# A change to a kernel

A Trainium2 kernel in raw Bass. Each change is traced through the code before it is run; then its result is given, and at the end why.

## The inputs

From the reference program:

~~~python
D_MODEL = 1024
BATCH = 1
SEQ = 256
DEPTH = 2
CHUNK = 64
PLE_DIM = 256
EPS = 1e-6
N_EVEN = (DEPTH + 1) // 2
N_ODD = DEPTH // 2
MIX_WIDTH = D_MODEL
A_HEADS = 8
A_HEAD_DIM = MIX_WIDTH // 2 // A_HEADS
A_WIDTH = A_HEADS * A_HEAD_DIM
GMLP_BLOCK = 128
B_WIDTH = MIX_WIDTH - A_WIDTH
CONV_W = 3
AB_IN = 2 * A_WIDTH + 3 * B_WIDTH
C_HEAD_DIM = 128
C_HEADS = D_MODEL // C_HEAD_DIM
C_WIDTH = C_HEADS * C_HEAD_DIM
D_FF = ((8 * D_MODEL // 3 + 127) // 128) * 128
N_EXPERTS = 8
TOP_K = 2
E_FF = 7 * D_MODEL // 2
kernel_name = "hybrid_gmlp_shortconv_hgrn2_moe_trunk"
_drawn_inputs = setup_inputs
def setup_inputs(seed: int = 0) -> dict:
    key = jax.random.key(seed)
    ks = iter(jax.random.split(key, 32))
    f32 = jnp.float32
    def nrm(shape, scale):
        return jax.random.normal(next(ks), shape, f32) * scale
    return {
        "x": nrm((BATCH, SEQ, D_MODEL), 1.0),
        "p": nrm((DEPTH, BATCH, SEQ, PLE_DIM), 1.0),
        "norm_g": 1.0 + nrm((DEPTH, 4, D_MODEL), 0.1),
        "w_in_ab": nrm((N_EVEN, D_MODEL, AB_IN), D_MODEL ** -0.5),
        "a_ln_g": 1.0 + nrm((N_EVEN, A_WIDTH), 0.1),
        "a_ln_b": nrm((N_EVEN, A_WIDTH), 0.1),
        "a_ws": nrm((N_EVEN, A_HEADS, GMLP_BLOCK, GMLP_BLOCK), GMLP_BLOCK ** -0.5),
        "a_bs": 1.0 + nrm((N_EVEN, A_HEADS, GMLP_BLOCK), 0.1),
        "b_conv": nrm((N_EVEN, CONV_W, B_WIDTH), CONV_W ** -0.5),
        "w_out_ab": nrm((N_EVEN, MIX_WIDTH, D_MODEL), MIX_WIDTH ** -0.5),
        "ffn_w_gu": nrm((N_EVEN, D_MODEL, 2 * D_FF), D_MODEL ** -0.5),
        "ffn_w_down": nrm((N_EVEN, D_FF, D_MODEL), D_FF ** -0.5),
        "w_in_c": nrm((N_ODD, D_MODEL, 4 * C_WIDTH), D_MODEL ** -0.5),
        "lb_param": nrm((DEPTH, C_WIDTH), 0.5),
        "c_onorm_g": 1.0 + nrm((N_ODD, C_WIDTH), 0.1),
        "w_out_c": nrm((N_ODD, C_WIDTH, D_MODEL), C_WIDTH ** -0.5),
        "w_router": nrm((N_ODD, D_MODEL, N_EXPERTS), D_MODEL ** -0.5),
        "b_router": nrm((N_ODD, N_EXPERTS), 0.01),
        "e_w_gu": nrm((N_ODD, N_EXPERTS, D_MODEL, 2 * E_FF), D_MODEL ** -0.5),
        "e_w_down": nrm((N_ODD, N_EXPERTS, E_FF, D_MODEL), E_FF ** -0.5),
        "ple_w_proj": nrm((DEPTH, PLE_DIM, D_MODEL), PLE_DIM ** -0.5),
        "ple_w_gate": nrm((DEPTH, D_MODEL, D_MODEL), D_MODEL ** -0.5),
    }
def setup_inputs(seed=0):
    import zlib
    import numpy as np
    out = dict(_drawn_inputs(seed))
    spreads = {}
    factors = {}
    for name, (base, spread) in spreads.items():
        noise = np.random.default_rng([zlib.crc32(name.encode()), seed]).standard_normal(out[name].shape)
        drawn = base * np.exp(spread * noise) if base else spread * noise
        out[name] = __import__('jax').numpy.asarray(drawn.astype(out[name].dtype))
    for name, factor in factors.items():
        out[name] = (out[name] * factor).astype(out[name].dtype)
    return out
~~~

## The kernel

This version passes the check below. Parts that the changes do not touch are left out, as marked.

~~~python
from contextlib import ExitStack
import concourse.bass as bass
from concourse import mybir
ALU = mybir.AluOpType
ACT = mybir.ActivationFunctionType
AXX = mybir.AxisListType.X
F32 = mybir.dt.float32
F32R = mybir.dt.float32r
BF16 = mybir.dt.bfloat16
I32 = mybir.dt.int32
U8 = mybir.dt.uint8
P = 128
RING = 6
# ... lines 14 to 16 left out
N = 512
EPS = 1e-6
V_N00, V_N02, V_N10, V_N12, V_LB0, V_LB1, V_ABS, V_CONV, V_ON, V_COLS = 0, 8, 16, 24, 32, 40, 48, 56, 68, 76
def trunk(nc, x_d, pT_d, columns_d, norm_g, w_in_ab, a_ln_g, a_ln_b, wsT_d, w_out_ab, ffn_w_gu,
          ffn_w_down, w_in_c, c_onorm_g, w_out_c, w_router, b_router, e_w_gu, e_w_down,
          ple_w_proj, ple_w_gate, out_d):
    _, SEQ, D = x_d.shape
    T = SEQ // P
    KT = D // P
    HK = KT // 2
    FF = ffn_w_down.shape[1]
    FB = FF // 256
# ... lines 29 to 37 left out
    HEADS, HD = 8, 128
# ... lines 39 to 41 left out
    G_OUT = G_AB + 2 * 5
    G_FFN = G_OUT + 4
    G_PLE0 = G_FFN + 3 * FB
# ... lines 45 to 47 left out
    assert G_MOE % RING == 0 and ITEM % RING == 0 and G_MOE % RAW == 0
    with ExitStack() as ctx:
        def sb(name, shape, dt=F32):
            return ctx.enter_context(nc.sbuf_tensor(name, shape, dt))
        def sem(name):
            return ctx.enter_context(nc.semaphore(name))
        raw = sb("raw", [P, RAW, GW])
        w_hi = sb("w_hi", [P, RING, GW], F32R)
        w_lo = sb("w_lo", [P, RING, GW], F32R)
# ... lines 57 to 61 left out
        hT_hi = sb("hT_hi", [P, N], F32R)
        hT_lo = sb("hT_lo", [P, N], F32R)
        he = sb("he", [P, MAIN])
        SC = sb("SC", [P, 9 * 1024 + 8])
        ident = sb("ident", [P, P])
        ident16 = sb("ident16", [P, P], BF16)
        ones = sb("ones", [P, P], BF16)
        before = sb("before", [P, P], BF16)
# ... lines 70 to 80 left out
        means = sb("means", [P, 8 * T])
        exponent = sb("exponent", [P, 1])
        rt = sb("rt", [P, 384])
        marks_cur = sb("marks_cur", [P, 4 + 2 * T])
        marks = marks_cur[:, 0:4]
        cur = marks_cur[:, 4:4 + 2 * T].rearrange("p (k t) -> p k t", k=2)
        PS = ctx.enter_context(nc.psum_tensor("PS", [P, 8, N], F32))
        def area(k, n=1):
            return SC[:, 1024 * k:1024 * (k + n)]
        av = area(0).rearrange("p (t n) -> p t n", t=T)
        xb = area(1).rearrange("p (t n) -> p t n", t=T)
        bg = area(2).rearrange("p (t n) -> p t n", t=T)
        wsT = area(4).rearrange("p (h i) -> p h i", h=AH)
        lng = SC[:, 5 * 1024:5 * 1024 + AW]
        lnb = SC[:, 5 * 1024 + AW:6 * 1024]
        vc = area(6).rearrange("p (t n) -> p t n", t=T)
        sq = area(7).rearrange("p (t n) -> p t n", t=T)
        cT = SC[:, 8 * 1024:8 * 1024 + HK * (SEQ + 2)].rearrange("p (k s) -> p k s", k=HK)
        conv = area(5).rearrange("p (k s) -> p k s", k=HK)
        ybT = area(7).rearrange("p (k s) -> p k s", k=HK)
        uu = xn[:, 0, :].rearrange("p (t n) -> p t n", t=T)
        ya = xn[:, 1, :].rearrange("p (t n) -> p t n", t=T)
        yg = (area(5).rearrange("p (c n) -> p c n", c=2), area(8).rearrange("p (c n) -> p c n", c=2))
        PAIRS = (FB - 3) // 2 - 1
        hT_views = tuple(v[:, :].rearrange("p (k c) -> p k c", c=P) for v in (hT_hi, hT_lo))
# ... lines 106 to 111 stand in the diff
        pT_in = SC[:, 4 * 1024 + 512:5 * 1024]
        embeds = (area(6, 2).rearrange("p (t c n) -> p t c n", t=T, c=2),
                  area(0, 2).rearrange("p (t c n) -> p t c n", t=T, c=2))
        yx = xn[:, :, :].rearrange("p t (c n) -> p t c n", c=2)
        qT = area(0, 2).rearrange("p (h s) -> p h s", h=HEADS)
        kT = area(2, 2).rearrange("p (h s) -> p h s", h=HEADS)
        attn = area(4, 2).rearrange("p (h t n) -> p h t n", h=HEADS, t=T)
        attx = area(6).rearrange("p (h n) -> p h n", h=HEADS)
        iv = area(7, 2).rearrange("p (t n) -> p t n", t=T)
        f_nat = area(4, 2).rearrange("p (t n) -> p t n", t=T)
        q_nat = area(7, 2).rearrange("p (t n) -> p t n", t=T)
        fT = xn[:, :, :].rearrange("p t n -> p (t n)").rearrange("p (h s) -> p h s", h=HEADS)
        tot = area(6)
        oo = area(0, 2).rearrange("p (t n) -> p t n", t=T)
        osq = (junk[:, :].bitcast(F32), area(3))
        gg = xn
        x_cols = area(0, 2).rearrange("p (t k c) -> p t k c", t=T, k=KT)
        acc = area(0, 2).rearrange("p (t n) -> p t n", t=T)
        yo = area(0)
        xg_rows = area(1)
        ROWS = 2 * SEQ
        ybuf = nc.dram_tensor("ybuf", [ROWS + P, D], F32).ap()
        xbuf = nc.dram_tensor("xbuf", [SEQ, D], F32).ap()
        spare = seg[:, :, :].rearrange("p k n -> p (k n)").bitcast(F32)
        row = spare[:, 0:T * (ITEMS + 2)].rearrange("p (t j) -> p t j", t=T)
# ... lines 137 to 147 left out
        moved_at = SC[:, 4 * 1024 + T * P + T * P // 2:4 * 1024 + 2 * T * P]
        sel = SC[:, 4 * 1024:4 * 1024 + T * P].rearrange("p (t c) -> p t c", t=T)
        sel16 = SC[:, 4 * 1024 + T * P:4 * 1024 + T * P + T * P // 2].bitcast(BF16).rearrange("p (t c) -> p t c", t=T)
        x_half = [sem(f"x_half{h}") for h in range(2)]
        x_full = sem("x_full1")
        raw_full = [(sem(f"raw_full{i}a"), sem(f"raw_full{i}b")) for i in range(RING)]
        hi_done, lo_done, used = sem("hi_done"), sem("lo_done"), sem("used")
        onorm_full = sem("onorm_full")
        gain_full, gain_free = sem("gain_full"), sem("gain_free")
        columns_full, router_full, ws_full, ln_full, p_full = (
            sem("columns_full"), sem("router_full"), sem("ws_full"), sem("ln_full"), sem("p_full"))
        consts, seg_in = sem("consts"), sem("seg_in")
        s_wsE = sem("wsT_ready")
        columns_by_dve, columns_by_act = sem("columns_by_dve"), sem("columns_by_act")
        wr_scaled, total_done = sem("wr_scaled"), sem("total_done")
        xT_psum, xT_act, xT_ready = sem("xT_psum"), sem("xT_act"), sem("xT_ready")
        xn_ready = sem("xn_ready")
        ss_ready, rstd_ready = sem("ss_ready"), sem("rstd_ready")
        mean_ready, y_rstd_ready = sem("mean_ready"), sem("y_rstd_ready")
        y_squared = sem("y_squared")
        x_ready, y_half = sem("x_ready"), sem("y_half")
        v_gelu, vn_ready, xb_ready, c_ready, bg_ready, u_ready = (
            sem("v_gelu"), sem("vn_ready"), sem("xb_ready"), sem("c_ready"), sem("bg_ready"), sem("u_ready"))
        cT_psum, cT_ready, bgT_psum, yb_ready, gm_done, ya_ready = (
            sem("cT_psum"), sem("cT_ready"), sem("bgT_psum"), sem("yb_ready"), sem("gm_done"), sem("ya_ready"))
        yT_psum, ybT_ready, yb_act, ya_act, yaT_ready = sem("yT_psum"), sem("ybT_ready"), sem("yb_act"), sem("ya_act"), sem("yaT_ready")
# ... lines 174 to 180 stand in the diff
            sem("fT_psum"), sem("fT_act"), sem("k_ready"), sem("qT_psum"), sem("qT_act"))
        qk_ready, at_done, attn_ready, gate_half = sem("qk_ready"), sem("at_done"), sem("attn_ready"), sem("gate_half")
        o_done, o_sq, o_ready = sem("o_done"), sem("o_sq"), sem("o_ready")
        met, fifth_done = sem("met"), sem("fifth_done")
        exp_ask, exp_done = sem("exp_ask"), sem("exp_done")
        lg_done, lg_max, lg_exp, sel_cnt, cnt_done, table_ready = (
            sem("lg_done"), sem("lg_max"), sem("lg_exp"), sem("sel_cnt"), sem("cnt_done"), sem("table_ready"))
        sel_ready, tsel_psum, selT_ready = sem("sel_ready"), sem("tsel_psum"), sem("selT_ready")
        gat_done, xg_act, xg_ready = sem("gathered"), sem("xg_act"), sem("xg_ready")
        ye_rest = sem("ye_rest")
        go_act, go_dve = sem("go_act"), sem("go_dve")
        ye_act, sc_done, acc_done = sem("ye_act"), sem("scattered"), sem("acc_done")
        x_stored, src_ready, x_rows, rows_held = sem("x_stored"), sem("src_ready"), sem("x_rows"), sem("rows_held")
        rows_zero, rows_psum, dst_ready, y_evac, rows_written, y_loaded, y_seen = (
            sem("rows_zero"), sem("rows_psum"), sem("dst_ready"), sem("y_evac"), sem("rows_written"), sem("y_loaded"),
            sem("y_seen"))
        rank_ready, acc_scaled = sem("rank_ready"), sem("acc_scaled")
        dve_step, pool_step = sem("dve_step"), sem("pool_step")
        stored = sem("stored")
        more_raw = [area(k, 2) for k in (2, 5, 7)]
        def raw_slot(g):
            return g % RAW if g < G_MOE else g % RING
        def raw_part(g, s):
            k = raw_slot(g)
            return raw[:, k, s * HW:(s + 1) * HW] if k < RAW else more_raw[k - RAW][:, s * HW:(s + 1) * HW]
        def raw_count(g, turns):
            if g < G_MOE:
                return turns * (16 * RING // RAW) + 16 * (g // RAW + 1)
            return turns * 16 + 16 * ((g - G_MOE) // RING + 1 + (G_MOE // RAW if g % RING < RAW else 0))
# ... lines 210 to 233 left out
        def _(sp):
            def load(g, src, turns=0, first=False):
                back = RAW if g < G_MOE or first else RING
                for s in range(2):
                    part = slice(s * HW, (s + 1) * HW)
                    if g >= RAW:
                        free = lo_done if g < G_MOE or first else used
                        sp.wait_ge(free, turns * 2 * RING + (2 * (g - back) + s + 1))
# ... lines 242 to 261 left out
            with sp.Fori(0, (FB - 1) // 2) as it:
                for j in range(2):
                    load_gu(G_FFN + 2 + 3 * j, 2 * it + j + 1, it)
                    load_down(G_FFN + 4 + 3 * j, 2 * it + j, it)
            load_down(G_PLE0 - 1, FB - 1)
# ... lines 267 to 283 left out
            def unit_gu(g, e, u, turns, first=False):
                for q in range(4):
                    if first and q == RAW:
                        sp.wait_ge(o_ready, T)
                    src = e_w_gu[bass.ds(e, 1), bass.ds(u * 4 + q, 1), :, :]
                    load(g + q, src.rearrange("e g p n -> p (e g n)"), turns, first and q < RAW)
            def unit_down(g, e, u, turns):
                for j in range(2):
                    for s in range(2):
                        src = dn[bass.ds(e, 1), bass.ds(u * (N * D) + (2 * j + s) * P * D, P * D)]
                        sp.wait_ge(used, turns * 2 * RING + (2 * (g + j - RING) + s + 1))
# ... lines 295 to 327 left out
        def _(pool):
# ... lines 329 to 333 left out
            step(pool.memset(ident[:, :], 0.0))
            step(pool.affine_select(out=ident[:, :], in_=ident[:, :], compare_op=ALU.not_equal, fill=1.0, base=0,
# ... lines 336 to 413 left out
            pool.wait_ge(used, last_item * (EU * 2 * RING) + (2 * (G_MOE + ITEM - 4)))
# ... lines 415 to 419 left out
        def _(pe):
# ... lines 421 to 426 left out
            def part(g, s, t, pair, h, first, last):
                for j in (2 * s, 2 * s + 1):
                    r = slice(j * N, (j + 1) * N)
                    tok = slice(t * P, (t + 1) * P)
                    m = split_matmul(PS[:, banks_of[pair][t], :], xT_hi[:, HK * h + j, tok], xT_lo[:, HK * h + j, tok],
                                     w_hi[:, g % RING, r], w_lo[:, g % RING, r],
                                     first and j == 0, last and j == HK - 1)
                return m
            def half_granule(g, pair, h, first, last, turns=0):
                for s in range(2):
                    pe.wait_ge(lo_done, turns * 2 * RING + (2 * g + s + 1))
                    for t in range(T):
                        m = part(g, s, t, pair, h, first, last)
                    m.then_inc(used, 1)
            def seg(g, pair, h, t, first, last, ready=None, closing=False, turns=0):
                if ready is not None:
                    pe.wait_ge(xT_ready, 2 * (ready + t) + h + 1)
                for s in range(2):
                    if t == 0:
                        pe.wait_ge(lo_done, turns * 2 * RING + (2 * g + s + 1))
                    m = part(g, s, t, pair, h, first, last)
                    if t == T - 1:
                        m.then_inc(used, 1)
# ... lines 450 to 452 left out
            def tile_by_tile(granules, ready, turn=(), closing=False, turns=0):
                for t in range(T):
                    for g, pair, h, first, last in granules:
                        if g == granules[-1][0] and t < len(turn):
                            turn[t]()
                        seg(g, pair, h, t, first, last, ready, closing and last, turns)
            def turn_half(src, t, b, final=False):
                for j in range(HK):
                    kt = HK * b + j
                    m = pe.transpose(PS[:, tile_bank(t, final) + b, j * P:(j + 1) * P], src[:, t, kt * P:(kt + 1) * P],
                                     ident[:, :])
# ... lines 464 to 490 left out
            for k in range(HK):
                for t in range(T):
                    c = (k % 2) * SEQ + t * P
                    m = pe.transpose(PS[:, 2 + k // 2, c:c + P], xb[:, t, k * P:(k + 1) * P], ident[:, :])
# ... lines 495 to 498 left out
            for k in range(HK):
                for t in range(T):
                    c = (k % 2) * SEQ + t * P
                    m = pe.transpose(PS[:, 4 + k // 2, c:c + P], bg[:, t, k * P:(k + 1) * P], ident[:, :])
            m.then_inc(bgT_psum, 1)
            half_granule(G_AB + 9, 0, 0, False, True)
            pe.wait_ge(s_wsE, 1)
            pe.wait_ge(vn_ready, 1)
            pe.wait_ge(cT_ready, 1)
            for h in range(AH):
                o = PS[:, 2 + h // 4, (h % 4) * P:(h % 4 + 1) * P].rearrange("p (t d) -> p t d", t=T)
                m = pe.matmul(o, wsT[:, h, :], vc[:, :, h * AD:(h + 1) * AD], start=True, stop=True,
                              skip_group_check=True)
            m.then_inc(gm_done, 1)
            pe.wait_ge(yb_ready, 1)
            seg(G_OUT, OUT, 1, 0, True, False)
            seg(G_OUT + 1, OUT + 1, 1, 0, True, False)
            pe.wait_ge(ya_ready, 1)
            for k in range(HK):
                for t in range(T):
                    c = (k % 2) * SEQ + t * P
                    m = pe.transpose(PS[:, k // 2, c:c + P], ya[:, t, k * P:(k + 1) * P], ident[:, :])
            m.then_inc(yT_psum, 1)
            seg(G_OUT, OUT, 1, 1, True, False)
            pe.wait_ge(yaT_ready, 1)
            seg(G_OUT + 2, OUT, 0, 0, False, True, closing=True)
            seg(G_OUT + 3, OUT + 1, 0, 0, False, True, closing=True)
            seg(G_OUT + 1, OUT + 1, 1, 1, True, False)
            seg(G_OUT + 2, OUT, 0, 1, False, True)
            turn_x(0, 0)
            seg(G_OUT + 3, OUT + 1, 0, 1, False, True)
# ... lines 530 to 543 stand in the diff
                                    w_hi[:, g % RING, w], w_lo[:, g % RING, w], start, stop)
            def down_half(g, r, turns=0, first=False):
                pe.wait_ge(lo_done, turns * 2 * RING + (2 * g + r + 1))
                for c in range(2):
                    for t in range(T):
                        m = down_part(g, r, c, t, first and r == 0, False)
                m.then_inc(used, 1)
            def ffn_down(g, n, turns=0, first=False):
                pe.wait_ge(hT_ready, n)
                for r in range(2):
                    down_half(g, r, turns, first)
            def ffn_last(g, n):
                pe.wait_ge(hT_ready, n)
                pe.wait_ge(lo_done, 2 * g + 2)
                for t in range(T):
                    for c in range(2):
                        for r in range(2):
                            m = down_part(g, r, c, t, False, r == 1, hT_last)
                            if t == T - 1 and c == 1:
                                m.then_inc(used, 1)
                        if not (t == T - 1 and c == 1):
                            m.then_inc(y_half, 1)
            def gu_seg(k, t):
                seg(G_FFN + k, k // 2, k % 2, t, k % 2 == 0, k % 2 == 1, T)
            for k in range(3):
                gu_seg(k, 0)
            turn_x(0, 1)
# ... lines 571 to 587 stand in the diff
            for j in range(2):
                ffn_block(j, PAIRS - 1)
            ffn_block(0, PAIRS)
# ... lines 591 to 597 stand in the diff
                pe.wait_ge(lo_done, turns * 2 * RING + (2 * g + kk + 1))
                for c in range(2):
                    for t in range(T):
                        a_hi, a_lo = (v[:, kk * T + t, :] for v in pT_split[layer])
                        w = slice(kk * D + c * N, kk * D + (c + 1) * N)
                        m = split_matmul(PS[:, embed_banks[layer][2 * c + t], :], a_hi, a_lo,
                                         w_hi[:, g % RING, w], w_lo[:, g % RING, w], kk == 0, kk == 1)
                if counts[kk]:
                    m.then_inc(used, counts[kk])
            def ple_gate(g, stage, xt, following, final, turns=0):
                pair = OUT_FINAL if final else OUT
                tile_by_tile([(g + j, pair + j // 2, j % 2, j % 2 == 0, j % 2 == 1) for j in range(4)],
                             xt, [lambda: turn_x(stage, 1, final)] + following, True, turns)
            pe.wait_ge(pT_ready, 1)
            proj_half(0, G_PLE0, 0)
            turn_x(1, 0)
            proj_half(0, G_PLE0, 1)
            ple_gate(G_PLE0 + 1, 1, 2 * T, [lambda: turn_x(2, 0)], False)
            def proj(n, evac=None):
                c, h = n // 2, n % 2
                if evac:
                    pe.wait_ge(*evac)
                half_granule(G_INC + n, c % 2, h, h == 0, h == 1)
            def proj_part(n, s):
                h = n % 2
# ... lines 623 to 625 left out
                m.then_inc(used, 1)
            def proj_quarter(n, s, t):
# ... lines 628 to 631 left out
                if t == T - 1:
                    m.then_inc(used, 1)
            def turn_heads(src, signal):
                for hd in range(HEADS):
                    for t in range(T):
                        c = (hd % 2) * SEQ + t * P
                        m = pe.transpose(PS[:, 4 + hd // 2, c:c + P], src[:, t, hd * P:(hd + 1) * P], ident[:, :])
# ... lines 639 to 776 left out
            def turn_xg(n):
                pe.wait_ge(x_rows, n * 16)
                for k in range(KT):
                    m = pe.transpose(PS[:, 6 + k // HK, (k % HK) * P:(k % HK) * P + CAP], xg_rows[0:CAP, k * P:(k + 1) * P],
                                     ident[0:CAP, 0:CAP])
# ... lines 782 to 799 left out
            def unit_gu(g, turns, sides=(0, 1), quarters=False):
                for side in sides:
                    for k in range(KT):
# ... lines 803 to 810 left out
                        if j % 2:
                            m.then_inc(used, 1)
            def unit_turn(n):
                pe.wait_ge(h_ready, n)
                for b in range(3):
                    for a in range(0, P, 32):
                        m = pe.matmul(PS[a:a + 32, 2, b * P:(b + 1) * P], hh[:, b * P + a:b * P + a + 32], ident[:, :],
                                      start=True, stop=True, skip_group_check=True)
                m.then_inc(hT_psum, 1)
# ... lines 820 to 826 left out
            def unit_down(g, n, turns, first=False):
                pe.wait_ge(hT_ready, n)
                for j in range(2):
                    for r in range(2):
                        landed(g + j, r, turns)
                        for c in range(2):
                            m = down_round(g, j, r, c, first and j == 0 and r == 0, True)
                        m.then_inc(used, 1)
            def last_down(g, n, turns):
                pe.wait_ge(hT_ready, n)
                for j, r, c in ((0, 0, 0), (0, 0, 1), (0, 1, 0), (0, 1, 1), (1, 0, 0), (1, 1, 0), (1, 0, 1), (1, 1, 1)):
# ... lines 838 to 840 left out
                    if c == 1:
                        m.then_inc(used, 1)
                    elif j == 1 and r == 1:
                        m.then_inc(y_half, 1)
            def item(i, last, first=False):
                if first:
                    pe.wait_ge(silu_done, FB + 1)
                    unit_gu(G_MOE + 4, 0, (0,))
                    unit_turn(FB + 1)
# ... lines 850 to 858 left out
                unit_down(G_MOE + 8, i * EU + (FB + 1), i * EU, True)
                unit_turn(i * EU + (FB + 2))
                if not last:
                    turn_xg(i + 1)
                with pe.Fori(1, EU - 1 if last else EU) as u:
# ... lines 864 to 866 left out
                    unit_down(G_MOE + 8, i * EU + u + (FB + 1), i * EU + u)
                    unit_turn(i * EU + u + (FB + 2))
                if last:
# ... lines 870 to 872 left out
                    last_down(G_MOE + ITEM - 2, i * EU + (FB + EU), i * EU)
# ... lines 874 to 906 left out
        def _(act):
            def hi(g, turns=0):
                for s in range(2):
                    part = slice(s * HW, (s + 1) * HW)
                    if g >= RING:
                        act.wait_ge(used, turns * 2 * RING + (2 * (g - RING) + s + 1))
                    act.wait_ge(raw_full[raw_slot(g)][s], raw_count(g, turns))
                    act.activation(w_hi[:, g % RING, part], raw_part(g, s), ACT.Copy).then_inc(hi_done, 1)
            def product(g, turns=0):
                act.wait_ge(used, turns * 2 * RING + 2 * g)
# ... lines 917 to 919 left out
            def xT_half(t, n, v, b, final=False):
                act.wait_ge(xT_psum, 2 * T * n + 2 * t + b + 1)
                if v is None:
                    act.activation(xT_hi[:, HK * b:HK * (b + 1), t * P:(t + 1) * P],
                                   PS[:, tile_bank(t, final) + b, :].rearrange("p (k c) -> p k c", k=HK),
                                   ACT.Copy).then_inc(xT_act, 1)
                    return
                for j in range(HK):
                    kt, src = HK * b + j, PS[:, tile_bank(t, final) + b, j * P:(j + 1) * P]
                    m = act.activation(xT_hi[:, kt, t * P:(t + 1) * P], src, ACT.Copy,
# ... lines 930 to 953 left out
            act.activation(sg[:, 0:1], ones[:, 0:1], ACT.Copy)
# ... lines 955 to 962 left out
            for k in range(KT):
                m = act.activation(wr[:, k, :], wr[:, k, :], ACT.Copy, scale=vcol[:, V_N12 + k:V_N12 + k + 1])
# ... lines 965 to 972 left out
            by_tile(xb, PS[:, 2:4, :], ACT.Copy, 0, xb_ready)
            his(9, 12)
            product(G_AB + 8)
            by_tile(bg, PS[:, 6:8, :], ACT.Copy, 0, bg_ready)
            act.wait_ge(cT_psum, 1)
            act.activation(cT[:, :, 2:SEQ + 2], PS[:, 2:4, :].rearrange("p b (k s) -> p (b k) s", k=2),
                           ACT.Copy).then_inc(cT_ready, 1)
            hi(12)
            product(G_AB + 9)
            act.wait_ge(ybT_ready, 1)
            act.activation(xT_hi[:, HK:KT, :], ybT, ACT.Copy).then_inc(yb_act, 1)
            product(G_AB + 10)
            by_tile(uu, PS[:, 0:2, :], ACT.Gelu_apprx_tanh, 0, u_ready)
            hi(13)
            act.wait_ge(yT_psum, 1)
            act.activation(xT_hi[:, 0:HK, :], PS[:, 0:2, :].rearrange("p b (k s) -> p (b k) s", k=2),
                           ACT.Copy).then_inc(ya_act, 1)
            his(14, 16)
            for c in range(2):
                act.wait_ge(y_half, Y_OUT + c + 1)
                square_psum(0, c)
            his(16, 18)
            xT(0, 1, V_N02)
            for c in range(2):
                product(G_OUT + 3 + c)
                square_psum(1, c)
            square_x(0)
            his(18, 20)
            xT(1, 1, V_N02)
            square_x(1)
            def silu(b):
                for t in range(T):
# ... lines 1005 to 1029 stand in the diff
                product(G_FFN + 10 + 3 * j, it)
                silu(3 + j)
                hi(29 + 3 * j, it)
# ... lines 1033 to 1044 stand in the diff
            def gate(t, c, final=False):
                act.activation(embeds[1 if final else 0][:, t, c, :], PS[:, tile_bank(t, final) + c, :], ACT.Sigmoid).then_inc(gate_act, 1)
            product(G_PLE0 - 2)
            pT(1)
            for c in range(2):
                act.wait_ge(y_half, Y_FFN + c + 1)
                square_psum(0, c)
            act.wait_ge(y_half, Y_FFN + 3)
            square_psum(1, 0)
            product(G_PLE0)
            square_psum(1, 1)
            xT(0, 2, None)
            his(51, 52)
            product(G_PLE0 + 1)
            xT(1, 2, None)
            his(52, 54)
            for t in range(T):
                if t:
                    his(54, 56)
                for c in range(2):
                    if t == 0:
                        act.wait_ge(y_half, Y_PLE0 + c + 1)
                    else:
                        product(G_PLE0 + 3 + 2 * c)
                    gate(t, c)
# ... lines 1070 to 1074 left out
            by_tile(f_nat[:, :, 0:N], PS[:, 0:2, :], ACT.Copy, 2, f_evac)
            his(59, 61)
            product(G_INC + 4)
            by_tile(f_nat[:, :, N:D], PS[:, 2:4, :], ACT.Copy, 2, f_evac)
            his(61, 62)
            product(G_INC + 6)
            by_tile(q_nat[:, :, 0:N], PS[:, 0:2, :], ACT.Copy, 2, q_evac)
# ... lines 1082 to 1087 left out
            by_tile(q_nat[:, :, N:D], PS[:, 2:4, :], ACT.Copy, 2, q_evac)
# ... lines 1089 to 1095 left out
            by_tile(iv[:, :, 0:N], PS[:, 0:2, :], ACT.Copy, 2, i_evac)
            hi(67)
            product(G_INC + 12)
            by_tile(iv[:, :, N:D], PS[:, 2:4, :], ACT.Copy, 2, i_evac)
            act.wait_ge(at_done, 6)
            act.wait_ge(met, 1)
            for a in range(0, P, 32):
                c = a // 2
                m = act.activation(attn[a:a + 16, :, :, a + 16:a + 32].rearrange("p h t n -> p (h t) n"),
                                   PS[a:a + 16, level_bank(5):level_bank(5) + 2, :].rearrange(
                                       "p b (g n) -> p (b g) n", n=P // 2)[:, :, c:c + 16], ACT.Copy)
# ... lines 1107 to 1109 left out
            for a in range(0, P, P // 2):
                c = a // 2
                act.activation(attn[a:a + 32, :, :, a + 32:a + 64].rearrange("p h t n -> p (h t) n"),
                               PS[a:a + 32, level_bank(6):level_bank(6) + 2, :].rearrange(
                                   "p b (g n) -> p (b g) n", n=P // 2)[:, :, c:c + 32], ACT.Copy)
            act.wait_ge(at_done, 8)
            act.activation(attn[0:P // 2, :, :, P // 2:P].rearrange("p h t n -> p (h t) n"),
                           PS[0:P // 2, level_bank(7):level_bank(7) + 2, :].rearrange("p b (g n) -> p (b g) n", n=P // 2),
                           ACT.Copy).then_inc(attn_ready, 1)
# ... lines 1119 to 1138 left out
            def x_columns(t):
                act.wait_ge(xT_psum, 2 * T * 5 + 2 * t + 2)
                act.activation(x_cols[:, t, HK:KT, :],
                               PS[:, tile_bank(t, False) + 1, :].rearrange("p (k c) -> p k c", k=HK), ACT.Copy).then_inc(columns_by_act, 1)
            def scale_x(t):
                act.wait_ge(rstd_ready, 3 * T + t + 1)
                act.activation(xn[:, t, :], x[:, t, :], ACT.Copy, scale=rstd(3, t)).then_inc(xn_ready, 1)
# ... lines 1146 to 1148 left out
            square_half(0, 0)
            square_half(0, 1)
            x_columns(0)
            for c in range(2):
                product(G_OUTC + 2 + 2 * c)
                square_psum(1, c)
            scale_x(0)
            square_half(1, 0)
            square_half(1, 1)
            x_columns(1)
            scale_x(1)
            for quarter in (0, 2):
                act.wait_ge(gat_done, quarter + 1)
                for k in (2 * quarter, 2 * quarter + 1):
                    m = act.activation(xe[:, k, :], PS[:, GATHERED[quarter], (k % 2) * P:(k % 2) * P + CAP], ACT.Copy,
                                       scale=vcol[:, V_N12 + k:V_N12 + k + 1])
                m.then_inc(xg_act, 1)
            act.wait_ge(lg_max, 1)
            act.activation(rt[:, 2 * E:4 * E], rt[:, 4 * E:6 * E], ACT.Exp).then_inc(lg_exp, 1)
            def xg(n):
                act.wait_ge(gat_done, n * 2 + 1)
                for k in range(HK):
                    m = act.activation(xe[:, k, :], PS[:, 6, k * P:k * P + CAP], ACT.Copy,
                                       scale=vcol[:, V_N12 + k:V_N12 + k + 1])
                m.then_inc(go_act, 1)
            def unit_silu():
                act.activation(sg[:, 0:MAIN], PS[:, 0, 0:MAIN], ACT.Silu).then_inc(silu_done, 1)
            def unit_hT(n):
                act.wait_ge(hT_psum, n)
                act.activation(he[:, :], PS[:, 2, 0:MAIN], ACT.Copy).then_inc(hT_ready, 1)
            def hi_tail(j, turns):
                for s in range(2):
                    part = slice(s * HW, (s + 1) * HW)
                    act.wait_ge(raw_full[j][s], raw_count(G_MOE + j, turns))
                    act.activation(w_hi[:, j, part], raw_part(G_MOE + j, s), ACT.Copy).then_inc(hi_done, 1)
            act.activation(wr[:, 0, 0:1], ones[:, 0:1], ACT.Silu)
            def output(g, turns):
                product(g, turns)
                halves = yo.rearrange("p (c n) -> p c n", c=2)
                act.activation(halves[0:CAP, :, 0:MAIN], PS[0:CAP, 4:6, 0:MAIN], ACT.Copy)
                for k in range(3):
                    m = act.activation(halves[32 * k:32 * (k + 1), :, MAIN:N], PS[CAP:P, 4:6, k * P:(k + 1) * P], ACT.Copy)
                m.then_inc(y_evac, 1)
            def item(i, last, first=False):
                product(G_MOE + 2, i * EU)
                unit_silu()
                if not first:
                    act.sem_inc(go_act, 1)
                    act.wait_ge(rows_written, i * 16)
                output(G_MOE + 4, i * EU)
                unit_hT(i * EU + (FB + 1))
                if last:
                    act.wait_ge(tsel_psum, 1)
                    act.activation(selT[0:CAP, :, :], PS[0:CAP, 3, 0:T * P].rearrange("p (t c) -> p t c", t=T),
                                   ACT.Copy).then_inc(selT_ready, 1)
                def unit(u, end):
                    product(G_MOE + 8, i * EU + u)
# ... lines 1206 to 1213 left out
                    unit_hT(i * EU + u + (FB + 2))
                with act.Fori(0, EU - 2) as u:
                    unit(u, False)
                if last:
                    act.wait_ge(rank_ready, 1)
                    act.wait_ge(y_loaded, 32)
                    for t in range(T):
                        act.activation(acc[:, t, :], acc[:, t, :], ACT.Copy, scale=by_rank[:, 0, t:t + 1]).then_inc(acc_scaled, 1)
# ... lines 1222 to 1232 left out
            for c in range(2):
# ... lines 1234 to 1237 left out
                act.activation(ye[0:CAP, c * N:c * N + MAIN], PS[0:CAP, 4 + c, 0:MAIN], ACT.Copy).then_inc(ye_act, 1)
# ... lines 1239 to 1257 left out
        def _(dve):
# ... lines 1259 to 1267 left out
            def lo_half(g, s, turns=0):
                part = slice(s * HW, (s + 1) * HW)
                dve.wait_ge(hi_done, turns * 2 * RING + (2 * g + s + 1))
                dve.tensor_tensor(w_lo[:, g % RING, part], raw_part(g, s), w_hi[:, g % RING, part].bitcast(F32),
                                  ALU.subtract).then_inc(lo_done, 1)
# ... lines 1273 to 1314 left out
            def xT_half(t, n, v, b, final=False):
                dve.wait_ge(xT_act, 2 * T * (5 if final else n) + 2 * t + b + 1)
                if v is None:
                    part = (slice(None), slice(HK * b, HK * (b + 1)), slice(t * P, (t + 1) * P))
                    dve.tensor_tensor(xT_lo[part], PS[:, tile_bank(t, final) + b, :].rearrange("p (k c) -> p k c", k=HK),
                                      xT_hi[part].bitcast(F32), ALU.subtract).then_inc(xT_ready, 1)
                    return
                for j in range(HK):
                    kt, src = HK * b + j, PS[:, tile_bank(t, final) + b, j * P:(j + 1) * P]
                    dst, up = xT_lo[:, kt, t * P:(t + 1) * P], xT_hi[:, kt, t * P:(t + 1) * P].bitcast(F32)
                    m = dve.scalar_tensor_tensor(out=dst, in0=src, scalar=vcol[:, v + kt:v + kt + 1],
                                                 in1=up, op0=ALU.mult, op1=ALU.subtract)
# ... lines 1327 to 1340 left out
            step(dve.tensor_tensor(lbc[:, 2, :], l0, lbc[:, 0, :], ALU.subtract))
            step(dve.tensor_tensor(lbc[:, 3, :], l1, lbc[:, 0, :], ALU.subtract))
# ... lines 1343 to 1358 left out
            emit(dve.tensor_copy(ident16[:, :], ident[:, :]))
# ... lines 1360 to 1365 left out
            step(dve.tensor_tensor(lbc[:, 0, :], lbc[:, 2, :], lbc[:, 0, :], ALU.subtract))
# ... lines 1367 to 1377 left out
            step(dve.tensor_tensor(ch, vh, m1.unsqueeze(2).broadcast_to([P, AG, AD]), ALU.subtract))
            lo(8)
            dve.wait_ge(xb_ready, 1)
            dve.wait_ge(used, 2 * (G_AB + 6))
# ... lines 1382 to 1411 left out
            dve.tensor_tensor(xT_lo[:, HK:KT, :], ybT, xT_hi[:, HK:KT, :].bitcast(F32), ALU.subtract).then_inc(yb_ready, 1)
# ... lines 1413 to 1419 left out
                m = dve.scalar_tensor_tensor(out=ya[:, :, cols], in0=src, scalar=vcol[:, V_ABS + h:V_ABS + h + 1],
                                             in1=uu[:, :, cols], op0=ALU.add, op1=ALU.mult)
            m.then_inc(ya_ready, 1)
            lo(12)
            lo_half(13, 0)
            dve.wait_ge(ya_act, 1)
            dve.tensor_tensor(xT_lo[:, 0:HK, :], PS[:, 0:2, :].rearrange("p b (k s) -> p (b k) s", k=2),
                              xT_hi[:, 0:HK, :].bitcast(F32), ALU.subtract).then_inc(yaT_ready, 1)
            lo_half(13, 1)
            los(14, 16)
            for c in range(2):
                dve.wait_ge(y_half, Y_OUT + c + 1)
                weigh_psum(0, c, 1)
            stats_y(0, 0)
            add_y(0, 0)
            lo(16)
            xT(0, 1, V_N02)
            for c in range(2):
                dve.wait_ge(used, 2 * (G_OUT + 3 + c))
                weigh_psum(1, c, 1)
            stats_y(0, 1)
            add_y(0, 1)
            lo(17)
            norm_x(1, 0)
            lo(18)
# ... lines 1445 to 1471 stand in the diff
                hidden(2 * it + (j + 4), 3 + j)
                lo(29 + 3 * j, it)
# ... lines 1474 to 1485 stand in the diff
                up, low = pT_split[n - 1]
                dve.tensor_tensor(low, pT_in.rearrange("p (k c) -> p k c", c=P), up.bitcast(F32),
                                  ALU.subtract).then_inc(pT_ready, 1)
            def embed_half(n, t, c):
                g, xc = embeds[n][:, t, c, :], x[:, t, c * N:(c + 1) * N]
                dve.wait_ge(gate_act, 2 * T * n + 2 * t + c + 1)
                step(dve.tensor_tensor(g, g, PS[:, embed_banks[n][2 * c + t], :], ALU.mult))
                dve.tensor_tensor(xc, xc, g, ALU.add).then_inc(x_ready, 1)
            def embed(n, t):
                for c in range(2):
                    embed_half(n, t, c)
            pT(1)
            for c in range(2):
                dve.wait_ge(y_half, Y_FFN + c + 1)
                weigh_psum(0, c, 2)
            stats_y(1, 0)
            add_y(1, 0)
            dve.wait_ge(y_half, Y_FFN + 3)
            weigh_psum(1, 0, 2)
            dve.wait_ge(used, 2 * G_PLE0)
            weigh_psum(1, 1, 2)
            xT(0, 2, None)
            stats_y(1, 1)
            add_y(1, 1)
# ... lines 1510 to 1547 left out
            def meet_diagonal():
                for a in range(0, P, 32):
                    square = ident[a:a + 32, a:a + 32].unsqueeze(1).broadcast_to([32, T * HEADS, 32])
# ... lines 1551 to 1560 left out
            for lv in range(1, 8):
                width, blocks = 2 ** (lv - 1), HEADS * SEQ // 2 ** (lv - 1)
# ... lines 1563 to 1566 left out
                shape = [P, blocks // 2, width]
# ... lines 1568 to 1608 left out
            ranks = SC[:, 4 * 1024 + T * P:4 * 1024 + T * P + 2 * T * E * E].rearrange(
# ... lines 1610 to 1629 left out
            for c in range(2):
                dve.wait_ge(used, 2 * (G_OUTC + 2 + 2 * c))
# ... lines 1632 to 1655 left out
            step(dve.tensor_tensor(lm.rearrange(tE, t=T), lg.rearrange(tE, t=T), mx.unsqueeze(2).broadcast_to([P, T, E]),
                                   ALU.subtract))
# ... lines 1658 to 1706 left out
            def unit_hidden(n):
                dve.wait_ge(silu_done, n)
                dve.tensor_tensor(hh[:, 0:MAIN], sg[:, 0:MAIN], PS[:, 1, 0:MAIN], ALU.mult).then_inc(h_ready, 1)
            def lo_tail(j):
                for s in range(2):
                    part = slice(s * HW, (s + 1) * HW)
                    dve.wait_ge(hi_done, 2 * (G_MOE + j) + s + 1)
                    dve.tensor_tensor(w_lo[:, j, part], raw_part(G_MOE + j, s), w_hi[:, j, part].bitcast(F32),
                                      ALU.subtract).then_inc(lo_done, 1)
            def tables():
# ... lines 1717 to 1757 left out
                step(dve.tensor_tensor(tab[0][:, :, E + 1:E + 1 + XTRA], tab[0][:, :, E + 1:E + 1 + XTRA], passed,
                                       ALU.subtract))
                dve.tensor_copy(itab[0:1, 0:2 + XTRA], head[0:1, :]).then_inc(table_ready, 1)
            def rank_gates(last_item):
# ... lines 1762 to 1766 left out
                step(dve.tensor_tensor(part_gate, gates, part_gate, ALU.subtract))
# ... lines 1768 to 1782 left out
            def item(i, last):
# ... lines 1784 to 1786 left out
                def unit(u, end):
                    unit_hidden(i * EU + u + (FB + 2))
# ... lines 1789 to 1806 left out
                if not last:
                    unit_hidden(i * EU + EU + (FB + 1))
                    dve.sem_inc(go_dve, 1)
            dve.wait_ge(used, 2 * (G_MOE + 4))
            unit_hidden(FB + 1)
# ... lines 1812 to 1824 left out
            for c in range(2):
                if c == 0:
                    dve.wait_ge(y_half, Y_MOE + 1)
                else:
                    dve.wait_ge(used, ended * 2 * RING + 2 * G_MOE)
# ... lines 1830 to 1897 left out
~~~

## The check

Each version is built for the chip and then run in the instruction-level simulator with its race detector on. The run must end, and the outputs must be finite and agree with the reference within bounds. A version can fail by a data race, a semaphore race, a deadlock, NaN or inf, wrong values, a read of memory that it has not written, or a refusal by the build. The simulator fills memory that was never written with NaN and refuses most reads of bytes that still belong to an earlier tile. The race detector takes semaphore waits and drains, with what follows from them, as order. Queue order serves between TensorE's matmuls and transposes, except in the row-tile case below; on another engine it does not order a compute instruction's write after an earlier compute instruction's read, whatever the distance. It also counts as data races, when nothing orders them, two engines on one PSUM bank and 32-partition quadrant, reads included; two matmuls from different row tiles of one tiling mode into one bank and quadrant; and two Pool instructions in which different Q7 cores both read or both write the same 16 partitions, the cores being counted from each operand's start partition. A wait on an engine's compute instruction covers its earlier compute instructions. Most reads of SBUF or PSUM bytes last written under another tensor's name are refused, padding included.

## Change 1, to the kernel above

~~~diff
--- before.py
+++ after.py
@@ -106,6 +106,7 @@
         hT_last = (xT_hi[:, 0:HK, P:2 * P], xT_lo[:, 0:HK, P:2 * P])
         pT_split = ((xT_hi[:, HK:KT, P:2 * P], xT_lo[:, HK:KT, P:2 * P]),
                     (xT_hi[:, HK:KT, 0:P], xT_lo[:, HK:KT, 0:P]))
+        h_turned = SC[:, 3 * 1024:3 * 1024 + N]
         sg = junk[:, :].bitcast(F32)[:, 0:N]
         hh = junk[:, :].bitcast(F32)[:, N:2 * N]
         selT = junk[:, :].bitcast(F32).rearrange("p (t n) -> p t n", t=T)[:, :, MAIN:N]
@@ -174,7 +175,7 @@
         silu_done, h_ready, cur_step = sem("silu_done"), sem("h_ready"), sem("cur_step")
         hT_psum, hT_act, hT_ready = sem("hT_psum"), sem("hT_act"), sem("hT_ready")
         pT_act, pT_ready = sem("pT_act"), sem("pT_ready")
-        gate_act = sem("gate_act")
+        gate_act, turned = sem("gate_act"), sem("h_turned")
         f_evac, q_evac, i_evac, g_evac = (
             sem("f_evac"), sem("q_evac"), sem("i_evac"), sem("g_evac"))
         fT_psum, fT_act, k_ready, qT_psum, qT_act = (
@@ -530,14 +531,6 @@
             def ffn_gu(g, b, turns=0):
                 half_granule(g, b % 2, 0, True, False, turns)
                 half_granule(g + 1, b % 2, 1, False, True, turns)
-            def ffn_turn(n, b):
-                pe.wait_ge(h_ready, n)
-                hv = hh.rearrange("p (t q r) -> p t r q", t=T, r=2)
-                for r in range(2):
-                    for t in range(T):
-                        c = (r * T + t) * P
-                        m = pe.transpose(PS[:, 2 * (b % 2), c:c + P], hv[:, t, r, :], ident[:, :])
-                m.then_inc(hT_psum, 1)
             def down_part(g, r, c, t, start, stop, turned=hT_views):
                 w = slice(r * D + c * N, r * D + (c + 1) * N)
                 return split_matmul(PS[:, 4 + 2 * t + c, :], turned[0][:, r * T + t, :], turned[1][:, r * T + t, :],
@@ -571,17 +564,13 @@
             gu_seg(3, 0)
             for k in range(3):
                 gu_seg(k, 1)
-            ffn_turn(1, 0)
             gu_seg(3, 1)
             ffn_down(G_FFN + 4, 1, 0, True)
-            ffn_turn(2, 1)
             ffn_gu(G_FFN + 5, 2)
             ffn_down(G_FFN + 7, 2)
-            ffn_turn(3, 2)
             def ffn_block(j, it):
                 ffn_gu(G_FFN + 8 + 3 * j, 3 + j, it)
                 ffn_down(G_FFN + 10 + 3 * j, 2 * it + (j + 3), it)
-                ffn_turn(2 * it + (j + 4), 3 + j)
             with pe.Fori(0, PAIRS - 1) as it:
                 for j in range(2):
                     ffn_block(j, it)
@@ -591,7 +580,6 @@
             ffn_gu(G_FFN + 11, 4, PAIRS)
             pe.wait_ge(hT_ready, FB - 1)
             down_half(G_FFN + 13, 0, PAIRS)
-            ffn_turn(FB, 4)
             down_half(G_FFN + 13, 1, PAIRS)
             ffn_last(G_PLE0 - 1, FB)
             def proj_half(layer, g, kk, turns=0, counts=(1, 1)):
@@ -1005,25 +993,27 @@
                     m = act.activation(sg[:, t * 256:(t + 1) * 256], PS[:, 2 * (b % 2) + t, 0:256], ACT.Silu,
                                        scale=rstd(1, t))
                 m.then_inc(silu_done, 1)
-            def hT(n, b):
-                act.wait_ge(hT_psum, n)
-                act.activation(hT_hi[:, :], PS[:, b, :], ACT.Copy).then_inc(hT_act, 1)
+            def hT(n, it=0):
+                act.wait_ge(turned, 2 * it + n)
+                if n > 1:
+                    act.wait_ge(used, it * (2 * RING) + 2 * (G_FFN + 3 * n - 1))
+                act.activation(hT_hi[:, :], h_turned, ACT.Copy).then_inc(hT_act, 1)
             product(G_FFN + 2)
             act.wait_ge(rstd_ready, 2 * T)
             silu(0)
             hi(20)
-            hT(1, 0)
+            hT(1)
             hi(21)
             product(G_FFN + 4)
             silu(1)
             hi(22)
-            hT(2, 2)
+            hT(2)
             hi(23)
             his(24, 26)
             product(G_FFN + 7)
             silu(2)
             hi(26)
-            hT(3, 0)
+            hT(3)
             def ffn_block(j, it):
                 hi(27 + 3 * j, it)
                 hi(28 + 3 * j, it)
@@ -1033,12 +1023,12 @@
             with act.Fori(0, PAIRS) as it:
                 for j in range(2):
                     ffn_block(j, it)
-                    hT(2 * it + (j + 4), 2 * ((3 + j) % 2))
+                    hT(j + 4, it)
             ffn_block(0, PAIRS)
-            hT(FB - 1, 2)
+            hT(4, PAIRS)
             ffn_block(1, PAIRS)
-            act.wait_ge(hT_psum, FB)
-            act.activation(hT_last[0], PS[:, 0, :].rearrange("p (k c) -> p k c", k=HK), ACT.Copy).then_inc(hT_act, 1)
+            act.wait_ge(turned, FB)
+            act.activation(hT_last[0], h_turned.rearrange("p (k c) -> p k c", k=HK), ACT.Copy).then_inc(hT_act, 1)
             def pT(n):
                 act.wait_ge(p_full, 16 * n)
                 act.activation(pT_split[n - 1][0], pT_in.rearrange("p (k c) -> p k c", c=P), ACT.Copy).then_inc(pT_act, 1)
@@ -1445,27 +1435,38 @@
             xT(1, 1, V_N02)
             norm_x(1, 1)
             lo(19)
+            def turn_hidden(n):
+                dve.wait_ge(h_ready, n)
+                blocks = h_turned.rearrange("p (r t c) -> p r t c", r=2, t=T)
+                for of in range(0, P, 32):
+                    for to in range(0, P, 32):
+                        m = dve.transpose(blocks[to:to + 32, :, :, of:of + 32],
+                                          hh.rearrange("p (t q r) -> p r t q", t=T, r=2)[of:of + 32, :, :, to:to + 32])
+                m.then_inc(turned, 1)
             def hidden(n, b):
                 dve.wait_ge(silu_done, n)
+                if not (isinstance(n, int) and n == 1):
+                    dve.wait_ge(turned, n - 1)
                 for t in range(T):
                     cols = slice(t * 256, (t + 1) * 256)
                     m = dve.scalar_tensor_tensor(out=hh[:, cols], in0=PS[:, 2 * (b % 2) + t, 256:512], scalar=rstd(1, t),
                                                  in1=sg[:, cols], op0=ALU.mult, op1=ALU.mult)
                 m.then_inc(h_ready, 1)
-            def hT(n, b):
+                turn_hidden(n)
+            def hT(n):
                 dve.wait_ge(hT_act, n)
-                dve.tensor_tensor(hT_lo[:, :], PS[:, b, :], hT_hi[:, :].bitcast(F32), ALU.subtract).then_inc(hT_ready, 1)
+                dve.tensor_tensor(hT_lo[:, :], h_turned, hT_hi[:, :].bitcast(F32), ALU.subtract).then_inc(hT_ready, 1)
             hidden(1, 0)
             lo(20)
-            hT(1, 0)
+            hT(1)
             lo(21)
             hidden(2, 1)
             lo(22)
-            hT(2, 2)
+            hT(2)
             los(23, 26)
             hidden(3, 2)
             lo(26)
-            hT(3, 0)
+            hT(3)
             def ffn_block(j, it):
                 lo(27 + 3 * j, it)
                 lo(28 + 3 * j, it)
@@ -1474,12 +1475,12 @@
             with dve.Fori(0, PAIRS) as it:
                 for j in range(2):
                     ffn_block(j, it)
-                    hT(2 * it + (j + 4), 2 * ((3 + j) % 2))
+                    hT(2 * it + (j + 4))
             ffn_block(0, PAIRS)
-            hT(FB - 1, 2)
+            hT(FB - 1)
             ffn_block(1, PAIRS)
             dve.wait_ge(hT_act, FB)
-            dve.tensor_tensor(hT_last[1], PS[:, 0, :].rearrange("p (k c) -> p k c", k=HK), hT_last[0].bitcast(F32),
+            dve.tensor_tensor(hT_last[1], h_turned.rearrange("p (k c) -> p k c", k=HK), hT_last[0].bitcast(F32),
                               ALU.subtract).then_inc(hT_ready, 1)
             def pT(n):
                 dve.wait_ge(pT_act, n)
~~~

### Trace

1. Hunks in diff order.
- New view `h_turned = SC[:, 3 * 1024:3 * 1024 + N]`, 512 fp32 columns of area 3.
- New semaphore `turned` (named "h_turned").
- PE: `ffn_turn` is deleted, with its `pe.wait_ge(h_ready, n)`, its PE transposes into bank `2 * (b % 2)` and its `m.then_inc(hT_psum, 1)`. Every call goes.
- ACT: `hT` waits `turned` and `used` in place of `hT_psum`, and reads `h_turned`; the `hT_last` copy waits `turned` at FB.
- DVE: `turn_hidden` is added (16 transposes from `hh` to `h_turned`); `hidden` gains a `turned` wait and calls it; `hT` and the `hT_last[1]` subtract read `h_turned`.

2. Constants. D_FF = ((2730 + 127) // 128) * 128 = 2816, so FB = 2816 // 256 = 11. PAIRS = (11 - 3) // 2 - 1 = 3. T = 2, RING = 6.

3. Are the new transposes legal and complete? Each reads a 32-partition view of `hh` as (r, t, q) = 2 x 2 x 32 and writes 2 x 2 x 32 of `h_turned`, SBUF to SBUF. The Trainium skill's VectorE page says the DVE transpose works in independent 32x32 blocks. One input per instruction means the two-input quadrant hang does not apply. Looping `of` and `to` over 0, 32, 64, 96 covers all 128 partitions and all 512 columns. The result is `h_turned[to+i, r, t, of+j]` = `hh[of+j, t, to+i, r]`, which equals the removed PE layout at column (r*T+t)*P + token. Nothing printed speaks against this operand form, and the bytes are all written before `turned` rises.

4. Can `turn_hidden(2)` overwrite `h_turned` before `hT(1)` has been read? ACT's read comes before `hT_act` = 1, which DVE's `hT(1)` waits for. DVE's own read in `hT(1)` precedes `hidden(2)` on its queue, and `dve.wait_ge(h_ready, n)` waits on a DVE instruction later than that read. By the check, such a wait covers earlier instructions. Closed, and the same line repeats for every n.

5. Can `hidden(n)` overwrite `hh` under the transposes of n - 1? `dve.wait_ge(turned, n - 1)` covers all 16, since the increment sits on the last. n = 1 skips it because nothing was turned. In the loop n is an expression, so `isinstance` is false and the wait is emitted.

6. Does ACT wait long enough before overwriting `hT_hi`? For n = 2 the wait is `used` >= 2*(G_FFN+5), the completion of granule G_FFN+4, which `ffn_down` reads for hidden 1. For n = 3 it is 2*(G_FFN+8), past G_FFN+7. Middle trip it = 1, j = 0: n = 4 gives `turned` >= 6 and `used` >= 12 + 2*(G_FFN+11), past G_FFN+10 on turn 1, the down for hidden 5. The last, `hT(4, PAIRS)`: `turned` >= 10 and `used` >= 36 + 2*(G_FFN+11), past the down for hidden 9. DVE's `hT_lo` write follows through `hT_act`. The counts agree.

7. Did deleting `pe.wait_ge(h_ready, n)` leave the gate/up banks unprotected? `ffn_gu(G_FFN + 5, 2)` rewrites the banks of block 0 after `ffn_down(G_FFN + 4, 1, ...)`, which waits `hT_ready` >= 1. DVE raises that after `hidden(1)`, and `hT(1)` follows the ACT copy that waited for `turned`, hence for `h_ready`. Block 3 stands behind `hT_ready` >= 2 likewise. The final gate/up on turn PAIRS follows the `ffn_down` of hidden 9, and the banks it rewrites were last read by hidden 9. Closed by `pe.wait_ge(hT_ready, n)`.

8. Is `sg` overwritten early? ACT runs `hT(1)` before `silu(1)`, and `turned` >= 1 implies `hidden(1)` has read `sg`. The loop keeps the order silu, hT, silu. Closed.

9. Does the `hT_last` write race PE reads of `xT_hi`? `turned` = 11 follows `hidden(11)` and hence the last silu, whose preceding `product` waits for both last gate/up granules to be used. The last `xT` readers are finished. Closed.

10. Does area 3 clash? `more_raw` covers areas 2-3, but `raw_part` reaches it only with slots from RAW upwards, which come only at g >= G_MOE. `kT` and `osq` belong to the later layer. Earlier users in omitted lines cannot be checked.

11. Who else uses the semaphore that lost increments? In the MoE part `unit_turn` ends with `m.then_inc(hT_psum, 1)`, and ACT has `act.wait_ge(hT_psum, n)` in `unit_hT`, called as `unit_hT(i * EU + (FB + 1))`. Neither is touched. Before the change the FFN gave: turns 1, 2, 3; two loop trips of two, 4 to 7; `ffn_block` at PAIRS - 1, 8 and 9; `ffn_block(0, PAIRS)`, 10; `ffn_turn(FB, 4)`, 11. That is exactly FB = 11, so the first MoE turn made 12 = FB + 1.

12. After the change the FFN contributes 0. The PE's `item` with `first` runs `unit_turn(FB + 1)`, whose `h_ready` wait of 12 is still reached: 11 from `hidden` plus one from `unit_hidden(FB + 1)`. It raises `hT_psum` to 1. ACT at item 0 waits for 12.

13. Could PE go on and supply the missing eleven? Next printed are `unit_down(G_MOE + 8, i * EU + (FB + 1), ...)`, which begins `pe.wait_ge(hT_ready, n)` with n = 12, and only then `unit_turn(i * EU + (FB + 2))`. `hT_ready` holds 11 from the FFN (`hT` 1 to 10 plus the last). Its twelfth comes from `unit_hT`, behind the ACT wait that needs `hT_psum` 12. PE waits for ACT and ACT for PE. Lines 850-858 are omitted, but the old tally was exactly FB before the MoE and one per unit after, so no hidden increment fits there without breaking the old counts.

14. Ranking. The FFN itself appears sound: its buffers, banks and counts close in steps 3 to 9. The stuck wait occurs on every schedule, at the first expert unit, with `hT_psum` at 1 against 12. An unseen earlier user of area 3 is only possible, as is an unseen builder rule about the transpose. The forecast is a deadlock between `unit_hT` on ACT and `unit_down` on PE.

Verdict before the run: it deadlocks (chance of passing: 3 in 100).

### Result

The version deadlocked.

~~~text
DeadlockException: Deadlock detected!
simulate(): machine quiescent with 7 timeline(s) still parked — deadlock:
  Core 0: ACT waits for PE, PE waits for ACT.
  The program has branches, so an instruction said to be still to come may never run.
  Core 0: ACT is stuck at I-6142 (Activation, kernel.py:1168): hT_psum (Sem164) is 1 and must be >= 12. PE I-4193 (Matmult, kernel.py:805) would add 1, but comes 60 instructions after I-4129, where PE is stuck; 5 more instructions would add to it.
  Core 0: PE is stuck at I-4129 (EventSemaphore, just before kernel.py:781): hT_ready (Sem166) is 11 and must be >= 12. ACT I-6142 (Activation, kernel.py:1168) would add 1, but ACT is stuck at it; 8 more instructions would add to it.
  Core 0: PL is stuck at I-7841 (FusedRegOps, just before kernel.py:400): src_ready (Sem210) is 1 and must be >= 2. DVE I-7545 (TensorCopy, kernel.py:1787) would add 1, but comes 29 instructions after I-7483, where DVE is stuck.
  Core 0: DVE is stuck at I-7483 (TensorTensor, kernel.py:1710): silu_done (Sem161) is 12 and must be >= 13. ACT I-6155 (Activation, kernel.py:1165) would add 1, but comes 4 instructions after I-6142, where ACT is stuck; 7 more instructions would add to it.
  Core 0: SP is stuck at I-7770 (FusedRegOps, just before kernel.py:296): used (Sem117) is 160 and must be >= 161. PE I-4141 (Matmult, kernel.py:783) would add 1, but comes 12 instructions after I-4129, where PE is stuck; 76 more instructions would add to it.
~~~

## Trying a fix

Steps 11 to 13 found this fault: deleting `ffn_turn` removed FB = 11 increments of `hT_psum`. `unit_turn(FB + 1)` leaves the count at 1, while `unit_hT` waits for 12; PE then waits for `hT_ready` 12. The expert wait must count from zero.

~~~diff
--- before.py
+++ after.py
@@ -1165,5 +1165,5 @@
                 act.activation(sg[:, 0:MAIN], PS[:, 0, 0:MAIN], ACT.Silu).then_inc(silu_done, 1)
             def unit_hT(n):
-                act.wait_ge(hT_psum, n)
+                act.wait_ge(hT_psum, n - FB)
                 act.activation(he[:, :], PS[:, 2, 0:MAIN], ACT.Copy).then_inc(hT_ready, 1)
             def hi_tail(j, turns):
~~~

For expert unit FB + 1 the wait becomes 1, which `unit_turn(FB + 1)` supplies; each later unit adds one to both sides. `hT_ready` and `h_ready` keep their old tallies, since the FFN still raises both 11 times. The loop expression minus a constant builds as `turned, n - 1` does. What remains is a left-out wait on `hT_psum` with the old offset, or a race over area 3 that the deadlock hid; both look unlikely. Chance of passing: 88 in 100.

The patched version passed the check.

The passing run confirms the offset at item 0 and in the later units, and shows no fault that the deadlock hid; the patched version was not run on a chip. The patch cures the count and gives up nothing: the DVE transposes and the deleted PE turns stay as the change made them. Raising `hT_psum` from the FFN again would also serve, at the price of increments that no FFN wait uses.

## Why change 1 failed

The rule that decides the case comes from the code: a wait for a count has to be reachable by increments that do not themselves stand behind that wait. Before the change, the turns of the FFN supplied the difference between the expert part's own count and the absolute count that `unit_hT` asks for.

A chip would hang too, because the Trainium skill's page on debugging hangs lists an unsatisfiable set of semaphore waits as a cause (not run).

The trace in hindsight. The forecast was right. Steps 11 to 13 decided it, and they hold: the message shows `hT_psum` at 1 against 12 and `hT_ready` at 11 against 12. The recount of the old turns holds as well: 3 + 4 + 2 + 1 + 1 = 11.

Step 10 left earlier users of area 3 open, and step 13 reasoned across omitted lines by the old tally. The message bears out step 13. The patched version keeps `h_turned` and the DVE transposes, and it passed, which settles the doubts about area 3 and the transpose operands as far as the check reaches.

To carry over. When a change deletes a producer that increments a semaphore, find every other wait on that semaphore, later phases included. From each absolute count subtract the lost increments that it included, or supply them from somewhere that does not stand behind the wait.
